# A change to a kernel

A Trainium2 kernel in raw Bass. Each change is traced through the code before it is run; then its result is given, and at the end why.

## The inputs

From the reference program:

~~~python
D_MODEL = 1024
BATCH = 1
SEQ = 512
DEPTH = 2
DEC_BATCH = 8
DEC_SEQ = 1
PAST_LEN = 256
PAGE_SIZE = 128
N_A = DEPTH // 2
N_B = DEPTH - N_A
HEAD_DIM = 64
N_HEADS = D_MODEL // (2 * HEAD_DIM)
QK_DIM = N_HEADS * 2 * HEAD_DIM
V_DIM = N_HEADS * 2 * HEAD_DIM
D_FF = ((8 * D_MODEL // 3 + 255) // 256) * 256
CONV_WIDTH = 31
ROPE_THETA = 10000.0
Q_BLOCK = 128
EPS = 1e-6
LAMBDA_STD = 0.1
kernel_name = "yoco_conformer_diffattn_step"
_drawn_inputs = setup_inputs
def setup_inputs(seed: int = 0) -> dict:
    key = jax.random.key(seed)
    ks = jax.random.split(key, 32)
    n_pages = PAST_LEN // PAGE_SIZE
    n_pool = (DEC_BATCH * n_pages * 5) // 4
    f32 = jnp.float32
    nrm = lambda k, shape, s: jax.random.normal(k, shape, f32) * s
    gain = lambda k, shape: 1.0 + 0.02 * jax.random.normal(k, shape, f32)
    page_table = jax.random.permutation(ks[5], n_pool)[:DEC_BATCH * n_pages]
    page_table = page_table.reshape(DEC_BATCH, n_pages).astype(jnp.int32)
    return {
        "x_prompt": nrm(ks[0], (BATCH, SEQ, D_MODEL), 1.0),
        "x_sample": nrm(ks[1], (DEC_BATCH, DEC_SEQ, D_MODEL), 1.0),
        "state_conv": nrm(ks[2], (N_A, DEC_BATCH, CONV_WIDTH - 1, D_MODEL), 0.5),
        "cache_k": nrm(ks[3], (n_pool, PAGE_SIZE, N_HEADS, 2 * HEAD_DIM), 1.0),
        "cache_v": nrm(ks[4], (n_pool, PAGE_SIZE, N_HEADS, 2 * HEAD_DIM), 1.0),
        "page_table": page_table,
        "norm_ffn": gain(ks[6], (DEPTH, 2, D_MODEL)),
        "ffn_w_in": nrm(ks[7], (DEPTH, 2, D_MODEL, 2 * D_FF), D_MODEL ** -0.5),
        "ffn_w_out": nrm(ks[8], (DEPTH, 2, D_FF, D_MODEL), D_FF ** -0.5),
        "norm_mix": gain(ks[9], (DEPTH, D_MODEL)),
        "conv_w_in": nrm(ks[10], (N_A, D_MODEL, 2 * D_MODEL), D_MODEL ** -0.5),
        "conv_b_in": nrm(ks[11], (N_A, 2 * D_MODEL), 0.02),
        "conv_dw": nrm(ks[12], (N_A, CONV_WIDTH, D_MODEL), CONV_WIDTH ** -0.5),
        "conv_dw_b": nrm(ks[13], (N_A, D_MODEL), 0.02),
        "conv_ln_g": gain(ks[14], (N_A, D_MODEL)),
        "conv_ln_b": nrm(ks[15], (N_A, D_MODEL), 0.02),
        "conv_w_out": nrm(ks[16], (N_A, D_MODEL, D_MODEL), D_MODEL ** -0.5),
        "conv_b_out": nrm(ks[17], (N_A, D_MODEL), 0.02),
        "kv_norm": gain(ks[18], (D_MODEL,)),
        "w_kv": nrm(ks[19], (D_MODEL, QK_DIM + V_DIM), D_MODEL ** -0.5),
        "w_q": nrm(ks[20], (N_B, D_MODEL, QK_DIM), D_MODEL ** -0.5),
        "lambda_q1": nrm(ks[21], (N_B, HEAD_DIM), LAMBDA_STD),
        "lambda_k1": nrm(ks[22], (N_B, HEAD_DIM), LAMBDA_STD),
        "lambda_q2": nrm(ks[23], (N_B, HEAD_DIM), LAMBDA_STD),
        "lambda_k2": nrm(ks[24], (N_B, HEAD_DIM), LAMBDA_STD),
        "subln_g": gain(ks[25], (N_B, 2 * HEAD_DIM)),
        "w_o": nrm(ks[26], (N_B, V_DIM, D_MODEL), V_DIM ** -0.5),
        "norm_final": gain(ks[27], (D_MODEL,)),
    }
def setup_inputs(seed=0):
    import zlib
    import numpy as np
    out = dict(_drawn_inputs(seed))
    spreads = {}
    factors = {'norm_ffn': 3.76,
     'norm_mix': 2.667,
     'conv_b_in': 2.754,
     'conv_ln_g': 3.259,
     'conv_ln_b': 2.867,
     'kv_norm': 2.906,
     'lambda_q1': 4.077,
     'lambda_k1': 6.874,
     'subln_g': 41.346,
     'norm_final': 9.702,
     'conv_b_out': 5.392}
    for name, (base, spread) in spreads.items():
        noise = np.random.default_rng([zlib.crc32(name.encode()), seed]).standard_normal(out[name].shape)
        drawn = base * np.exp(spread * noise) if base else spread * noise
        out[name] = __import__('jax').numpy.asarray(drawn.astype(out[name].dtype))
    for name, factor in factors.items():
        out[name] = (out[name] * factor).astype(out[name].dtype)
    return out
~~~

## The kernel

This version passes the check below. Parts that the changes do not touch are left out, as marked.

~~~python
import math
from contextlib import ExitStack
import numpy as np
import concourse.bass as bass
from concourse import mybir
from concourse.alu_op_type import AluOpType as ALU
F32 = mybir.dt.float32
F32R = mybir.dt.float32r
BF16 = mybir.dt.bfloat16
I32 = mybir.dt.int32
ACT = mybir.ActivationFunctionType
AX = mybir.AxisListType
P = 128
D = 1024
KD = D // P
SEQ = 512
NS = 8
T = SEQ + NS
# ... lines 19 to 21 left out
HEADS = 8
HD = 64
# ... lines 24 to 33 left out
NEG = -1.0e30
# ... lines 35 to 40 left out
NVEC = _at
C_ID, C_ROT, C_MASK, C_PAIR, C_EVEN, C_ODD = 0, P, 2 * P, 3 * P, 3 * P + HD, 3 * P + HD + 1
NCST = C_ODD + 1
# ... lines 44 to 50 left out
def plan(w_in, w_out, c_in, c_out, w_kv, w_q, w_o):
# ... lines 52 to 57 left out
    def square(w):
        v = w.rearrange("(k p) (m c) -> p m k c", p=P, c=P)
        return lambda g, c: v[:, 4 * g + c, :, :]
# ... lines 61 to 63 left out
    phases = (ffn(0) + [Phase("conv_in", KD, 2 * KD, 1, pair(c_in[0], 1)), Phase("conv_out", KD, KD, 1, square(c_out[0]))]
              + ffn(1) + [Phase("k", KD, KD, 1, square(w_kv[:, 0:D])), Phase("v", KD, KD, 1, square(w_kv[:, D:2 * D]))]
              + ffn(2) + [Phase("q", KD, KD, 1, square(w_q[0])), Phase("o", KD, KD, 1, square(w_o[0]))] + ffn(3))
    chunk = unit = pairs = h = sets = 0
    for ph in phases:
        ph.chunk0, ph.unit0, ph.pair0, ph.h0 = chunk, unit, pairs, h
        chunk += ph.chunks
# ... lines 71 to 73 left out
        if ph.kind in ("up", "conv_in", "k", "q"):
# ... lines 75 to 78 left out
    for a, b in zip(phases, phases[1:]):
        a.next = b
    return phases
def trunk(nc, xT, vec_d, cst_d, rope_d, lam_d, stateT, state, cache_k, cache_v, pages, w_in, w_out, c_in, c_out,
          w_kv, w_q, w_o, y_d, conv_d, new_state_d, k_d, v_d, vs_d):
    q_dram = nc.dram_tensor("q_dram", (NS, D), F32, kind="Internal").ap()
    phases = plan(w_in, w_out, c_in, c_out, w_kv, w_q, w_o)
    KIND = {}
    for ph in phases:
        KIND.setdefault(ph.kind, []).append(ph)
    last_phase = phases[-1]
    with ExitStack() as ctx:
        def sb(name, shape, dt=F32):
            return ctx.enter_context(nc.sbuf_tensor(name, shape, dt))
        def sem(name):
            return ctx.enter_context(nc.semaphore(name))
        cursor = [-(-nc.sbuf_base // 32) * 32]
        top = cursor[0]
        def place(name, shape, dt=F32, at=None):
            size = int(np.prod(shape[1:])) * (2 if dt == BF16 else 4)
            if at is None:
# ... lines 100 to 113 left out
        acc = place("acc", [P, T])
        sq = place("sq", [P, 2, T])
# ... lines 116 to 118 left out
        vec = place("vec", [P, NVEC])
        cst = place("cst", [P, NCST])
        ones_d = place("ones_d", [P, P])
        ident_b = place("ident_b", [P, P], BF16)
        mask_b = place("mask_b", [P, P], BF16)
# ... lines 124 to 142 left out
        def over(base, size, items):
            made, at = [], base
            for name, shape in items:
                made.append(place(name, shape, at=at))
                at = where[name][1]
            assert at <= base + size, (items, at - base - size)
            return made
# ... lines 150 to 187 left out
        squared = sem("squared")
        sq_used = sem("sq_used")
        acc_copied = sem("acc_copied")
        summed = sem("summed")
        mean_done = sem("mean_done")
        var_done = sem("var_done")
        var_read = sem("var_read")
        inv_made = sem("inv_made")
        spread_done = sem("spread_done")
        rstd_made = sem("rstd_made")
        inputs = sem("inputs")
# ... lines 199 to 204 stand in the diff
        sin_done = sem("sin_done")
        rope_done = sem("rope_done")
        v_turned = sem("v_turned")
        v_copied = sem("v_copied")
        vs_copied = sem("vs_copied")
        kv_out = sem("kv_out")
        out_done = sem("out_done")
        glu_done = sem("glu_done")
        tap_made = sem("tap_made")
        tap_added = sem("tap_added")
        tapped = sem("tapped")
        diag_made = sem("diag_made")
        pe_tapped = sem("pe_tapped")
        joined = sem("joined")
        conv_done = sem("conv_done")
        centred = sem("centred")
        ln_scaled = sem("ln_scaled")
# ... lines 222 to 228 stand in the diff
        qb_full = [sem(f"qb_full{s}") for s in range(2)]
        v_page_used = sem("v_page_used")
        scores_done = sem("scores_done")
        max_done = sem("max_done")
        exp_done = sem("exp_done")
        a_done = sem("a_done")
        aT_done = sem("aT_done")
        aT_copied = sem("aT_copied")
        o_done = sem("o_done")
# ... lines 238 to 240 left out
        o_hi_made = sem("o_hi_made")
        o_lo_made = sem("o_lo_made")
        kprod_done = sem("kprod_done")
        kred_done = sem("kred_done")
        d_new, d_scores, d_max, d_exp, d_weights = (sem(n) for n in ("d_new", "d_scores", "d_max", "d_exp", "d_weights"))
        d_turned, d_turned_read, d_out, d_squared, d_stat, d_normed = (
            sem(n) for n in ("d_turned", "d_turned_read", "d_out", "d_squared", "d_stat", "d_normed"))
        d_inv, d_spread = sem("d_inv"), sem("d_spread")
        d_cleared, d_av_copied, d_av_turned = sem("d_cleared"), sem("d_av_copied"), sem("d_av_turned")
# ... lines 250 to 256 stand in the diff
        def groups(engine, ph, body, first=False, last=False):
            a, b = int(first), ph.groups - int(last)
            if ph.groups <= 2:
                a = b = ph.groups
                for g in range(a):
                    body(g)
                return
            if first:
                body(0)
# ... lines 266 to 269 left out
        def wait_then_address(engine, semaphore, value):
            engine.wait_ge(semaphore, value)
            if not isinstance(value, int):
                engine.wait_ge(inputs, N_IN)
        def coming(ph, g, c):
            if c < 2:
                return ph, g, c + 2
            if isinstance(g, int) and g == ph.groups - 1:
                return (ph.next, 0, c - 2) if ph.next else None
            return ph, g + 1, c - 2
        def col(name, i):
            at = VEC[name] + i
            return vec[:, at:at + 1] if isinstance(at, int) else vec[:, bass.ds(at, 1)]
        def at(tensor, m):
            return tensor[:, m, :] if isinstance(m, int) else tensor[:, bass.ds(m, 1), :].rearrange("p a t -> p (a t)")
# ... lines 285 to 288 left out
        SUMS_BEFORE = {("down", 0): KD, ("conv_out", 0): 2 * KD, ("down", 1): 3 * KD, ("down", 2): 4 * KD,
# ... lines 290 to 294 left out
        STEPS = HEADS * (SEQ // P)
# ... lines 296 to 298 left out
        def shares(m):
            return LAST_TAPS if isinstance(m, int) and m == KD - 1 else (DVE_TAPS, POOL_TAPS, PE_TAPS)
        def diagonal(m, i):
            return diag[:, (m + i // PE_TAPS) % 2 if isinstance(m, int) else m, i % PE_TAPS, :]
        def fresh(ph):
            return ph.kind in ("up", "conv_in", "k", "q") and not (ph.kind == "up" and ph.j == 2)
        @block.sync
        def _(sp):
            def load_chunk(ph, g, c):
                n = ph.chunk0 + 4 * g + c
                if not (isinstance(n, int) and n < 4):
                    wait_then_address(sp, weights_ready, n - 3)
                dst = raw[:, c, 0:ph.tiles * P].rearrange("p (k c) -> p k c", c=P)
                sp.dma_start(dst, ph.weights(g, c)).then_inc(raw_full[c], 16)
            def page_of(i, cache):
                pg = sp.value_load(pages_s[0:1, i:i + 1], min_val=0, max_val=NPOOL - 1)
                return cache[bass.ds(pg, 1), :, :].rearrange("a t f -> (a t) f")
            def load_page(i):
                if i >= len(K_SLOTS):
                    sp.wait_ge(kprod_done, i - len(K_SLOTS) + 1)
                s = i % len(K_SLOTS)
                sp.dma_start(K_SLOTS[s], page_of(i, cache_k)).then_inc(k_page_full[s], 16)
            def load_q(b):
                if b >= 2:
                    sp.wait_ge(kprod_done, NPG * (b - 1))
                sp.dma_start(qb[:, b % 2, :], q_dram[b:b + 1, :].broadcast_to([P, D])).then_inc(qb_full[b % 2], 16)
            def load_v_page(i):
                if i == 0:
                    sp.wait_ge(kprod_done, NS * NPG)
                if i >= len(V_SLOTS):
                    sp.wait_ge(v_page_used, i - len(V_SLOTS) + 1)
# ... lines 330 to 339 stand in the diff
            sp.dma_start(lam_row[0:1, :, :], lam_d).then_inc(inputs, 16)
            sp.dma_start(pages_s[0:1, :], pages).then_inc(inputs, 16)
            load_chunk(first_chunk, 0, 2)
            load_chunk(first_chunk, 0, 3)
            for ph in phases:
                if ph.kind == "o":
                    for c in range(4):
                        load_chunk(ph, 0, c)
                    sp.wait_ge(chunk_used, ph.chunk0)
                    sp.wait_ge(rope_done, 2 * KD)
                    for i in range(NS * NPG):
                        load_page(i)
                        if i == 1:
                            sp.wait_ge(q_stored, 16)
# ... lines 354 to 358 left out
                        load_chunk(ph, 1, c)
                elif ph.kind == "conv_in":
                    for g in range(ph.groups):
                        for c in range(4):
                            load_chunk(ph, g, c)
                else:
                    groups(sp, ph, lambda g: [load_chunk(ph, g, c) for c in range(4)
                                              if not (ph is first_chunk and isinstance(g, int))], first=ph is first_chunk)
            sp.wait_ge(kv_out, N_KV_OUT)
# ... lines 368 to 374 stand in the diff
                slot = c % 2 if ph.per == 1 else c // 2
                pe.wait_ge(weights_ready, n + 1)
                if part == 0 and not (isinstance(u, int) and u < 2):
# ... lines 378 to 385 stand in the diff
                    elif ph.kind == "conv_out":
                        hi, lo, need = h_hi[:, MIX + kk], h_lo[:, MIX + kk], (h_ready, ph.h0 - KD + kk + 1)
                    elif ph.kind == "o":
                        hi, lo, need = h_hi[:, MIX + kk], h_lo[:, MIX + kk], (o_lo_made, HEADS + 1)
                    else:
                        hi, lo, need = xg_hi[:, kk], xg_lo[:, kk], (xg_ready, KD * ph.set + kk + 1)
                    if opening:
                        pe.wait_ge(*need)
                    for i, (w, m) in enumerate(((w_hi, hi), (w_hi, lo), (w_lo, hi))):
                        for s in range(2):
                            mm = nc.tensor.matmul(unit[slot][:, s, :], w[:, c % 2, k * P:(k + 1) * P],
                                                  m[:, s * HALF:(s + 1) * HALF], start=kk == 0 and i == 0,
                                                  stop=kk == ph.per * ph.tiles - 1 and i == 2)
                mm.then_inc(chunk_used, 1)
            def mean(m, src, out):
                for s in range(2):
                    mm = nc.tensor.matmul(out[:, s, :], ones_d[:, :], src[:, s * HALF:(s + 1) * HALF],
# ... lines 403 to 418 left out
            def layer_norm(made):
                tap_products(KD - 1)
                for m in range(KD - 3, KD):
                    mm = conv_mean(m)
                mm.then_inc(mean_done, 1)
                pe.wait_ge(rstd_made, made)
                for m in range(KD):
                    pe.wait_ge(squared, 2 * KD + m + 1)
                    mean(m, sq[:, m % 2, :], ps_stat).then_inc(sq_used, 1)
                pe.wait_ge(acc_copied, 1)
                for i, b in enumerate(BLOCKS):
                    mm = nc.tensor.matmul(ps_all[:, 6, i:i + 1], acc[:, b:b + P], cst[:, C_ID:C_ID + 1], start=True, stop=True)
# ... lines 431 to 436 stand in the diff
                for i, b in enumerate(BLOCKS):
                    mm = nc.tensor.matmul(ps_var[:, i:i + 1], acc[:, b:b + P], ones_d[:, 0:1], start=True, stop=True)
                mm.then_inc(var_done, 1)
            def spread(made):
                pe.wait_ge(inv_made, made)
                for i, b in enumerate(BLOCKS):
                    half, at_b = divmod(b, HALF)
                    mm = nc.tensor.matmul(ps_stat[:, half, at_b:at_b + P], inv[:, i:i + 1].broadcast_to([P, P]),
                                          cst[:, C_ID:C_ID + P], start=True, stop=True)
                mm.then_inc(spread_done, 1)
            def rotate(r, u):
# ... lines 448 to 450 left out
                for s in range(2):
                    mm = nc.tensor.matmul(ps_rot[:, s, :], cst[:, C_ROT:C_ROT + P],
                                          t_gate[:, r % 2, s * HALF:(s + 1) * HALF], start=True, stop=True)
                mm.then_inc(rot_done, 1)
            def turn_v(m):
# ... lines 456 to 460 left out
                for t in range(SEQ // P):
                    mm = nc.tensor.transpose(ps_all[:, 6, t * P:(t + 1) * P], t_gate[:, m % 2, t * P:(t + 1) * P],
                                             cst[:, C_ID:C_ID + P])
                mm.then_inc(v_turned, 1)
            def scores(s):
# ... lines 466 to 469 left out
                for c in range(2):
                    rows = slice(c * HD, (c + 1) * HD)
                    nc.tensor.matmul(ps_all[:, 2 * (s % 2) + c, 0:keys], qT[rows, h, t * P:(t + 1) * P],
                                     kT[rows, h, 0:keys], start=True, stop=False)
                for c in range(2):
                    mm = nc.tensor.matmul(ps_all[:, 2 * (s % 2) + c, keys - P:keys], ident_b[:, :], mask_b[:, :],
                                          start=False, stop=True)
                mm.then_inc(scores_done, 1)
            def turn_a(s):
                pe.wait_ge(a_done, s + 1)
                if s >= 2:
                    pe.wait_ge(aT_copied, s - 1)
                for k in range(s % (SEQ // P) + 1):
                    mm = nc.tensor.transpose(ps_all[:, 4 + s % 2, k * P:(k + 1) * P],
                                             at_n[:, s % 2, k * P:(k + 1) * P], cst[:, C_ID:C_ID + P])
                mm.then_inc(aT_done, 1)
# ... lines 486 to 495 left out
            def head_stat(h):
# ... lines 497 to 499 left out
                for t in range(SEQ // P):
                    mm = nc.tensor.matmul(ps_all[:, 7, t:t + 1], sq[:, 0, t * P:(t + 1) * P], ones_d[:, 0:1], start=True, stop=True)
                mm.then_inc(o_stat, 1)
            def head_spread(h):
                pe.wait_ge(o_inv, h + 1)
                for t in range(SEQ // P):
                    mm = nc.tensor.matmul(ps_all[:, 7, t * P:(t + 1) * P], inv[:, t:t + 1].broadcast_to([P, P]),
                                          cst[:, C_ID:C_ID + P], start=True, stop=True)
                mm.then_inc(o_spread, 1)
            def turn_q():
                for h in range(HEADS):
                    mm = nc.tensor.transpose(ps_all[0:NS, 4 + h // 4, h % 4 * P:(h % 4 + 1) * P], qT[:, h, SEQ:T],
                                             cst[:, C_ID:C_ID + P])
                mm.then_inc(q_turned, 1)
            def sample_scores():
# ... lines 515 to 517 left out
                for g in range(NPG):
                    nc.tensor.transpose(ps_all[:, 7, g * P:(g + 1) * P], s_dec[:, g].rearrange("p b j -> p (b j)"),
                                        cst[:, C_ID:C_ID + P])
                nc.tensor.matmul(ps_all[:, 7, PAST:PAST + 1], z_dec[:, :, :, :].rearrange("p b h c -> p (b h c)"),
                                 ones_d[:, 0:1], start=True, stop=True).then_inc(d_scores, 1)
            def turn_samples():
                pe.wait_ge(o_normed, TURN_AT // 4)
                pe.wait_ge(d_weights, 1)
                for g in range(NPG):
                    nc.tensor.matmul(ps_all[:, 7, g * HD:(g + 1) * HD], p_dec[:, g * P:(g + 1) * P],
                                     cst[:, C_PAIR:C_PAIR + HD], start=True, stop=True)
                nc.tensor.matmul(ps_all[:, 7, 2 * HD:3 * HD], p_dec[:, PAST:PAST + 1].broadcast_to([P, P]),
                                 cst[:, C_PAIR:C_PAIR + HD], start=True, stop=True).then_inc(d_turned, 1)
            def sample_values(i):
                b, g = divmod(i, NPG)
                weights = at_dec[:, g].rearrange("p b c -> p (b c)")[:, b * HD:(b + 1) * HD]
                pe.wait_ge(v_page_full[i % len(V_SLOTS)], 16 * (i // len(V_SLOTS) + 1))
                for c in range(2):
                    mm = nc.tensor.matmul(ps_all[0:HD, 2 + c, :], weights, V_SLOTS[i % len(V_SLOTS)][:, c * SEQ:(c + 1) * SEQ],
                                          start=i == 0, stop=i == NS * NPG - 1)
                mm.then_inc(v_page_used, 1)
            def attention():
                pe.wait_ge(rope_done, 2 * KD)
# ... lines 541 to 559 stand in the diff
                            pe.wait_ge(d_exp, 1)
                        if s == TURN_AT + 2:
                            pe.wait_ge(d_turned_read, 1)
                        head_stat(h)
                    if t == 1 and 0 <= h < HEADS:
                        head_spread(h)
                    if s == SCORES_AT:
                        sample_scores()
                    if s == TURN_AT:
                        turn_samples()
                    if s >= STEPS:
                        for i in range(*((0, 6), (6, 10), (10, NS * NPG))[s - STEPS]):
                            sample_values(i)
                pe.wait_ge(d_av_copied, 2)
                for h in range(HEADS):
                    mm = nc.tensor.matmul(ps_all[:, 0, h * NS:(h + 1) * NS], av[:, h * P:(h + 1) * P],
                                          cst[0:HD, C_ID + h:C_ID + HD:HEADS], start=True, stop=True)
                mm.then_inc(d_av_turned, 1)
                pe.wait_ge(d_squared, 1)
                nc.tensor.matmul(ps_all[0:HD, 3, 0:1], dec_sq[:, :], ones_d[:, 0:1], start=True, stop=True
                                 ).then_inc(d_stat, 1)
# ... lines 581 to 587 stand in the diff
                if fresh(ph):
                    sums += KD
# ... lines 590 to 601 stand in the diff
                        elif ph.kind == "q":
                            rotate(KD + r, Q0 + r)
                        elif ph.kind == "v" and r >= 0:
                            turn_v(r)
                        if ph.kind == "conv_in" and c % 2:
                            m = 2 * g + c // 2
                            if m >= 1:
                                tap_products(m - 1)
                            if m >= 3:
                                conv_mean(m - 3)
# ... lines 612 to 616 left out
                made += fresh(ph)
                if ph is phases[0]:
# ... lines 619 to 628 left out
                elif ph.kind == "conv_in":
                    layer_norm(made)
                    made += 1
            variance(sums + KD, (rstd_made, made))
            spread(made + 1)
        @block.scalar
        def _(act):
            squares = [0]
            def round_hi(ph, g, c):
                n = ph.chunk0 + 4 * g + c
                act.wait_ge(raw_full[c], 16 * (ph.chunk0 // 4 + g + 1))
                if not (isinstance(n, int) and n < 2):
                    act.wait_ge(chunk_used, n - 1)
                w = ph.tiles * P
                nc.scalar.activation(w_hi[:, c % 2, 0:w], raw[:, c, 0:w], ACT.Copy).then_inc(hi_made, 1)
            def ahead(ph, g, c):
                to = coming(ph, g, c)
                if to:
# ... lines 647 to 667 stand in the diff
            def up(ph):
                def body(g):
                    for q in range(2):
                        u, p = ph.unit0 + 4 * g + 2 * q, ph.pair0 + 2 * g + q
                        ahead(ph, g, 2 * q)
                        act.wait_ge(drained, u + 1)
                        nc.scalar.activation(t_act[:, q, :], t_gate[:, q, :], ACT.Silu).then_inc(act_done, 1)
                        ahead(ph, g, 2 * q + 1)
                        wait_then_address(act, drained, u + 2)
                        if isinstance(g, int) and g == 0 and q == 0 and ph.j in (1, 2):
# ... lines 678 to 681 left out
                        nc.scalar.activation(at(h_hi, 2 * g + q), t_out[:, q, :], ACT.Copy).then_inc(h_hi_made, 1)
                groups(act, ph, body, first=True, last=True)
            def residual(ph):
                key = (ph.kind, ph.j)
                sums = SUMS_BEFORE[key]
                def body(g):
                    for c in range(4):
                        ahead(ph, g, c)
                        if c % ph.per == ph.per - 1:
                            m = (4 * g + c) if ph.per == 1 else 2 * g + c // 2
                            act.wait_ge(summed, sums + m - 1)
                            wait_then_address(act, drained, ph.unit0 + m + 1)
                            if SET_AFTER[key] is not None:
                                nc.scalar.activation(at(xg_hi, m), at(x, m), ACT.Copy, scale=gain(SET_AFTER[key], m)
                                                     ).then_inc(xg_hi_made, 1)
                            slot = (c if ph.per == 1 else c // 2) % 2
                            nc.scalar.activation(sq[:, slot, :], at(x, m), ACT.Square).then_inc(squared, 1)
                groups(act, ph, body, last=True)
            def conv_in(ph):
# ... lines 701 to 704 left out
                def diagonals(m, slot, first, count):
                    v, p, _ = shares(m)
                    for i in range(first, first + count):
                        nc.scalar.activation(diagonal(slot, i), cst[:, C_ID:C_ID + P], ACT.Copy,
                                             scale=col("dw", KD * (v + p + i) + m)).then_inc(diag_made, 1)
                def body(g):
                    for q in range(2):
                        m = 2 * g + q
                        following = None if isinstance(m, int) and m == KD - 1 else (g + q, 1 - q)
                        v, count, n = shares(m)
                        act.wait_ge(glu_done, m + 1)
                        for i in range(count):
                            if following and i == MID_HI:
                                ahead(ph, following[0], 2 * following[1])
                            if following and i == MID_GATE:
                                sigmoid(*following)
                                ahead(ph, following[0], 2 * following[1] + 1)
                                if not (isinstance(m, int) and m == 0):
# ... lines 723 to 730 left out
                            elif not (isinstance(m, int) and m == 0):
                                last = POOL_TAPS - 1 - (POOL_TAPS - 1 - i) % 3
                                wait_then_address(act, tap_added, (POOL_TAPS - 1) * (m - 1) + last)
                            nc.scalar.activation(tap[:, i % 3, :], glu[:, q, j:j + SEQ], ACT.Copy,
# ... lines 735 to 740 left out
                act.wait_ge(summed, 2 * KD)
                for m in range(KD):
# ... lines 743 to 745 left out
                    nc.scalar.activation(sq[:, m % 2, :], conv[:, m, :], ACT.Square).then_inc(squared, 1)
                act.dma_start(conv_d, tail[:, :, :]).then_inc(out_done, 16)
                for m in range(KD):
# ... lines 749 to 752 left out
                    nc.scalar.activation(h_hi[:, MIX + m, :], t_act[:, m % 2, :], ACT.Copy).then_inc(h_hi_made, 1)
# ... lines 754 to 765 left out
            def store_v(m):
                act.wait_ge(v_turned, m + 1)
                nc.scalar.activation(v_tok[:, m, :], ps_all[:, 6, :], ACT.Copy).then_inc(v_copied, 1)
# ... lines 769 to 783 left out
            def attention():
# ... lines 785 to 795 left out
                nc.scalar.activation(kprod[0:NS, :].rearrange("p (a c) -> p a c", a=2), ps_all[0:NS, 4:6, :], ACT.Copy
# ... lines 797 to 800 left out
                for s in range(STEPS + 5):
                    if s + 1 < STEPS:
                        exps(s + 1)
                    if s < STEPS:
                        keys = (s % 4 + 1) * P
                        act.wait_ge(aT_done, s + 1)
                        nc.scalar.activation(aT[:, s % 2, 0:keys], ps_all[:, 4 + s % 2, 0:keys], ACT.Copy
# ... lines 808 to 813 left out
                    if t == 0 and 0 <= h < HEADS:
                        act.wait_ge(o_normed, h + 1)
                        nc.scalar.activation(h_hi[:, MIX + h, 0:SEQ], sq[:, 1, 0:SEQ], ACT.Copy, scale=sub_g[:, 0:1]
                                             ).then_inc(o_hi_made, 1)
                    h, t = divmod(s - 4, 4)
                    if t == 0 and 0 <= h < HEADS:
                        act.wait_ge(o_done, h + 1)
                        nc.scalar.activation(acc[:, 0:SEQ], ps_all[:, 6, :], ACT.Copy)
                        nc.scalar.activation(sq[:, 0, 0:SEQ], ps_all[:, 6, :], ACT.Square).then_inc(o_squared, 1)
                act.wait_ge(v_page_used, NS * NPG)
                nc.scalar.activation(av[:, SEQ:D], ps_all[0:HD, 3, :], ACT.Copy).then_inc(d_av_copied, 1)
                act.wait_ge(d_out, 2)
                nc.scalar.activation(dec_sq[:, :], dec_o[:, :], ACT.Square).then_inc(d_squared, 1)
                act.wait_ge(d_normed, 1)
                nc.scalar.activation(h_hi[:, MIX:KF, SEQ:T], dec_n[:, :].rearrange("p (h b) -> p h b", h=HEADS),
                                     ACT.Copy, scale=sub_g[:, 0:1]).then_inc(o_hi_made, 1)
            for ph in phases:
# ... lines 831 to 846 left out
        def _(dve):
# ... lines 848 to 852 left out
            made = [0]
# ... lines 854 to 864 left out
                dve.wait_ge(xg_hi_made, KD * s + m + 1)
                nc.vector.scalar_tensor_tensor(at(xg_lo, m), at(x, m), gain(s, m), at(xg_hi, m), ALU.mult, ALU.subtract
                                               ).then_inc(xg_ready, 1)
            def rms(squares=ps_var):
                made[0] += 1
                dve.wait_ge(var_done, made[0])
                nc.vector.tensor_scalar(var[:, :], squares, EPS, None, ALU.add).then_inc(var_read, 1)
                dve.wait_ge(spread_done, made[0])
                nc.vector.tensor_copy(halves(rstd[:, :]), ps_stat).then_inc(rstd_made, 1)
# ... lines 874 to 884 stand in the diff
            nc.vector.tensor_reduce(lam_s[0:1, 0:2], lam_prod[0:1, :, :], AX.X, ALU.add).then_inc(lam_step, 1)
            dve.wait_ge(lam_step, 3)
            nc.vector.tensor_scalar(lam_s[0:1, 4:5], lam_s[0:1, 3:4], lam_s[0:1, 2:3], LAM_INIT, ALU.subtract, ALU.subtract
                                    ).then_inc(lam_step, 1)
            nc.vector.tensor_scalar(sub_g[:, :], col("sub", 0), 1.0 - LAM_INIT, None, ALU.mult)
            def spread_lambda():
                dve.wait_ge(lam_step, 5)
                link(nc.vector.tensor_scalar(neglam[:, :], ps_all[:, 6, 0:1], float(D), None, ALU.mult))
                nc.vector.scalar_tensor_tensor(pairco[:, :], cst[:, C_ODD:C_ODD + 1], neglam[:, :], cst[:, C_EVEN:C_EVEN + 1],
                                               ALU.mult, ALU.add)
# ... lines 895 to 907 left out
            def residual(ph):
                s = SET_AFTER[ph.kind, ph.j]
                def body(g):
                    for c in range(4):
# ... lines 912 to 915 left out
                        if last:
                            op, by = {"down": (ALU.mult, 0.5), "o": (ALU.mult, 1.0)}.get(ph.kind) or (ALU.add, col("b_out", m))
                            xm = halves(at(x, m))
                            nc.vector.scalar_tensor_tensor(xm, unit[slot], by, xm, op, ALU.add).then_inc(drained, 1)
                        ahead(ph, g, c)
                        if last and s is not None:
                            x_lo(s, m)
                groups(dve, ph, body, last=True)
            def taps(m, q, between):
                chains = (conv[:, m, 0:SEQ] if isinstance(m, int) else conv[:, bass.ds(m, 1), 0:SEQ].rearrange("p a t -> p (a t)"),
                          conv_b[:, :])
                for j in range(shares(m)[0]):
                    if j == MID_DVE:
                        between()
                    src = glu[:, q, j:j + SEQ]
                    w = col("dw", KD * j + m)
                    out = chains[j % 2]
                    if j == 0:
                        i = nc.vector.tensor_scalar(out, src, w, col("dw_b", m), ALU.mult, ALU.add)
                    elif j == 1:
                        i = nc.vector.tensor_scalar(out, src, w, None, ALU.mult)
                    else:
                        dve.wait_ge(tapped, DVE_TAPS * m + j - 1)
                        i = nc.vector.scalar_tensor_tensor(out, src, w, out, ALU.mult, ALU.add)
                    i.then_inc(tapped, 1)
                return chains
            def finish(m, q):
                a = conv[:, m, 0:SEQ] if isinstance(m, int) else conv[:, bass.ds(m, 1), 0:SEQ].rearrange("p a t -> p (a t)")
                dve.wait_ge(pe_tapped, m + 1)
                nc.vector.tensor_tensor(a, a, ps_all[:, 4 + q, :], ALU.add).then_inc(joined, 1)
                dve.wait_ge(joined, m + 1)
                dve.wait_ge(tap_added, (POOL_TAPS - 1) * m + shares(m)[1] - 1)
                nc.vector.tensor_tensor(a, a, conv_p[:, q, :], ALU.add).then_inc(conv_done, 1)
            def conv_in(ph):
# ... lines 950 to 955 left out
                def body(g):
                    for q in range(2):
                        n, m, p = ph.chunk0 + 4 * g + 2 * q, 2 * g + q, ph.pair0 + 2 * g + q
                        following = None if isinstance(m, int) and m == KD - 1 else (g + q, 1 - q)
# ... lines 960 to 963 left out
                        nc.vector.scalar_tensor_tensor(glu[:, q, CW - 1:CW - 1 + T], t_out[:, q, :], col("b_in", m), t_act[:, q, :],
                                                       ALU.add, ALU.mult).then_inc(glu_done, 1)
# ... lines 966 to 969 left out
                        win = window[:, m] if isinstance(m, int) else window[:, bass.ds(m, 1)].rearrange("p a j b -> p (a j) b")
                        nc.vector.tensor_copy(win[:, CW - 1, :], glu[:, q, CW - 1 + SEQ:CW - 1 + T]).then_inc(win_done, 2)
                        dve.wait_ge(win_done, 4 * m + 2)
                        w = vec[:, VEC["dw"] + m:VEC["dw"] + m + KD * (CW - 1) + 1:KD] if isinstance(m, int) else \
                            vec[:, bass.ds(VEC["dw"] + m, CW, KD)]
# ... lines 975 to 978 left out
                        nc.vector.tensor_tensor(a, a, b, ALU.add)
                        cs = conv[:, m, SEQ:T] if isinstance(m, int) else conv[:, bass.ds(m, 1), SEQ:T].rearrange("p a t -> p (a t)")
                        nc.vector.tensor_reduce(cs, swin[:, :, :].rearrange("p j b -> p b j"), AX.X, ALU.add).then_inc(win_done, 1)
                        dve.wait_ge(win_done, 4 * m + 4)
                        nc.vector.tensor_scalar(cs, cs, col("dw_b", m), None, ALU.add)
                        if not (isinstance(m, int) and m == 0):
# ... lines 985 to 994 left out
                nc.vector.tensor_copy(halves(acc[:, :]), ps_stat).then_inc(acc_copied, 1)
# ... lines 996 to 1041 left out
            def attention():
# ... lines 1043 to 1047 left out
                def combine(s):
# ... lines 1049 to 1055 left out
                    nc.vector.scalar_tensor_tensor(at_n[:, e, 0:keys], pr[:, e, 0, 0:keys], rl[:, e, 0:1], pr[:, e, 1, 0:keys],
                                                   ALU.mult, ALU.add).then_inc(a_done, 1)
                def own_scores():
                    nc.vector.memset(z_dec[:, :, :, :], 0.0).then_inc(d_new, 1)
                    dve.wait_ge(d_new, 1)
                    for c in range(2):
                        rows = slice(c * HD, (c + 1) * HD)
# ... lines 1063 to 1084 left out
                for s in range(STEPS + 6):
                    if s < STEPS:
                        combine(s)
                    if s + 2 < STEPS:
                        maxima(s + 2)
                    h, t = divmod(s - 6, 4)
                    if t == 0 and 0 <= h < HEADS:
                        dve.wait_ge(o_stat, h + 1)
                        nc.vector.tensor_scalar(var[:, 0:SEQ // P], ps_all[:, 7, 0:SEQ // P], D / P, EPS, ALU.mult, ALU.add).then_inc(o_var, 1)
                    if t == 1 and 0 <= h < HEADS:
                        dve.wait_ge(o_spread, h + 1)
                        nc.vector.tensor_tensor(sq[:, 1, 0:SEQ], ps_all[:, 7, :], acc[:, 0:SEQ], ALU.mult).then_inc(o_normed, 1)
                    h, t = divmod(s - 9, 4)
                    if t == 0 and 0 <= h < HEADS:
                        dve.wait_ge(o_hi_made, h + 1)
                        nc.vector.scalar_tensor_tensor(h_lo[:, MIX + h, 0:SEQ], sq[:, 1, 0:SEQ], sub_g[:, 0:1], h_hi[:, MIX + h, 0:SEQ],
# ... lines 1101 to 1109 left out
                    if 4 <= s < 4 + NS * NPG:
                        b, g = divmod(s - 4, NPG)
                        dve.wait_ge(kprod_done, s - 3)
                        nc.vector.tensor_reduce(s_dec[:, g, b, :], kprod[:, :].rearrange("p (j d) -> p j d", d=HD), AX.X,
                                                ALU.add).then_inc(kred_done, 1)
# ... lines 1115 to 1118 left out
                nc.vector.tensor_tensor(dec_o[:, :], ps_all[:, 0, 0:HD], own[:, :], ALU.add).then_inc(d_out, 1)
                dve.wait_ge(d_stat, 1)
                nc.vector.tensor_scalar(var[0:HD, 0:1], ps_all[0:HD, 3, 0:1], D / P, EPS, ALU.mult, ALU.add).then_inc(d_inv, 1)
# ... lines 1122 to 1126 left out
            for ph in phases:
                if fresh(ph):
                    rms()
                if ph.kind == "up":
                    up(ph)
                    if ph is phases[0]:
# ... lines 1133 to 1138 left out
                        attention()
                elif ph.kind == "v":
                    v(ph)
                else:
                    residual(ph)
            rms()
            for m in range(KD):
                nc.vector.scalar_tensor_tensor(x[:, m, :], x[:, m, :], col("final", m), rstd[:, :], ALU.mult, ALU.mult
                                               ).then_inc(final_done, 1)
        @block.gpsimd
# ... lines 1149 to 1155 stand in the diff
                else:
                    pool.wait_ge(summed, sums[0])
                    i = nc.gpsimd.tensor_tensor(acc[:, :], acc[:, :], src, ALU.add)
                i.then_inc(summed, 1)
                sums[0] += 1
            def add_squares():
                for m in range(KD):
                    squares[0] += 1
                    pool.wait_ge(squared, squares[0])
                    add_tile(m, sq[:, m % 2, :])
# ... lines 1166 to 1186 left out
            def conv_in(ph):
                for m in range(KD):
                    if m >= 2:
                        pool.wait_ge(conv_done, m - 1)
                    for i in range(1, shares(m)[1]):
                        pool.wait_ge(tap_made, POOL_TAPS * m + i + 1)
                        if i == 1:
                            s = nc.gpsimd.tensor_tensor(conv_p[:, m % 2, :], tap[:, 0, :], tap[:, 1, :], ALU.add)
                        else:
                            pool.wait_ge(tap_added, (POOL_TAPS - 1) * m + i - 1)
                            s = nc.gpsimd.tensor_tensor(conv_p[:, m % 2, :], conv_p[:, m % 2, :], tap[:, i % 3, :], ALU.add)
                        s.then_inc(tap_added, 1)
                squares[0] += KD
                rms()
            def rotary(ph):
                r0, u0 = (0, K0) if ph.kind == "k" else (KD, Q0)
                cs, out = (cs_k, k_new) if ph.kind == "k" else (cs_q, qT)
                def both(r):
                    pool.wait_ge(sin_done, r + 1)
                    pool.wait_ge(cos_done, r + 1)
                    nc.gpsimd.tensor_tensor(out[:, r - r0, :], t_act[:, r % 2, :], t_out[:, r % 2, :], ALU.add
# ... lines 1208 to 1232 left out
                pool.wait_ge(kred_done, NS * NPG)
                nc.gpsimd.memset(at_dec[:, :, :, :], 0.0).then_inc(d_cleared, 1)
                for h in range(NS * NPG // 4, HEADS):
                    head_power(h)
                pool.wait_ge(d_inv, 1)
                power(1, HD).then_inc(d_inv, 1)
            def power(n, rows=P):
                return nc.gpsimd.tensor_tensor(inv[0:rows, 0:n], var[0:rows, 0:n], minus_half[0:rows, 0:n], ALU.pow)
            made = [0]
            def rms():
# ... lines 1243 to 1249 stand in the diff
                    rms()
                if ph.kind == "up":
                    up(ph)
                elif ph.kind == "conv_in":
                    conv_in(ph)
                elif ph.kind in ("k", "q"):
                    rotary(ph)
                    if ph.kind == "q":
                        attention()
# ... lines 1259 to 1262 left out
                else:
                    add_squares()
            rms()
def kernel(**inputs):
    import concourse.bacc as bacc
    from concourse.bass_utils import run_bass_kernel_spmd
    a = {k: np.ascontiguousarray(v) for k, v in inputs.items()}
# ... lines 1270 to 1277 left out
    cst = np.concatenate([np.eye(P, dtype=f32), rot, np.where(i[None, :] > i[:, None], NEG, 0.0).astype(f32),
# ... lines 1279 to 1285 left out
    ins = {
        "xT": features(np.concatenate([a["x_prompt"].reshape(SEQ, D), a["x_sample"].reshape(NS, D)])),
        "vec": np.ascontiguousarray(rows.T),
        "cst": np.ascontiguousarray(cst),
# ... lines 1290 to 1314 left out
~~~

## The check

Each version is built for the chip and then run in the instruction-level simulator with its race detector on. The run must end, and the outputs must be finite and agree with the reference within bounds. A version can fail by a data race, a semaphore race, a deadlock, NaN or inf, wrong values, a read of memory that it has not written, or a refusal by the build. The simulator fills memory that was never written with NaN and refuses most reads of bytes that still belong to an earlier tile. The race detector takes semaphore waits and drains, with what follows from them, as order. Queue order serves between TensorE's matmuls and transposes, except in the row-tile case below; on another engine it does not order a compute instruction's write after an earlier compute instruction's read, whatever the distance. It also counts as data races, when nothing orders them, two engines on one PSUM bank and 32-partition quadrant, reads included; two matmuls from different row tiles of one tiling mode into one bank and quadrant; and two Pool instructions in which different Q7 cores both read or both write the same 16 partitions, the cores being counted from each operand's start partition. A wait on an engine's compute instruction covers its earlier compute instructions. Most reads of SBUF or PSUM bytes last written under another tensor's name are refused, padding included.

## Change 1, to the kernel above

~~~diff
--- before.py
+++ after.py
@@ -199,6 +199,7 @@
         in_state = sem("in_state")
         in_rope = [sem("in_rope_k"), sem("in_rope_q")]
         const_done = sem("const_done")
+        mask_made = sem("mask_made")
         lam_step = sem("lam_step")
         rot_done = sem("rot_done")
         cos_done = sem("cos_done")
@@ -222,7 +223,8 @@
         ln_done = sem("ln_done")
         dve_self = sem("dve_self")
         in_kt, in_vt = sem("in_kt"), sem("in_vt")
-        x_in = [sem(f"x_in{i}") for i in range(2)]
+        vec_in = sem("vec_in")
+        x_in = [sem(f"x_in{i}") for i in range(4)]
         k_page_full = [sem(f"k_page_full{s}") for s in range(5)]
         v_page_full = [sem(f"v_page_full{s}") for s in range(6)]
         q_turned, q_copied, q_stored = sem("q_turned"), sem("q_copied"), sem("q_stored")
@@ -250,7 +252,7 @@
         glu_pad = sem("glu_pad")
         win_done = sem("win_done")
         final_done = sem("final_done")
-        N_IN = 16 * 4
+        N_IN = 16 * 3
         N_KV_OUT = 16 * (2 * KD + 1)
         N_OUT = 16 * (KD + 2)
         block = ctx.enter_context(nc.Block())
@@ -330,10 +332,10 @@
                 s = i % len(V_SLOTS)
                 sp.dma_start(V_SLOTS[s], page_of(i, cache_v)).then_inc(v_page_full[s], 16)
             first_chunk = phases[0]
-            sp.dma_start(vec[:, :], vec_d).then_inc(inputs, 16)
+            sp.dma_start(vec[:, :], vec_d).then_inc(vec_in, 16)
             load_chunk(first_chunk, 0, 0)
-            for i in range(2):
-                k = slice(i * KD // 2, (i + 1) * KD // 2)
+            for i in range(len(x_in)):
+                k = slice(i * KD // len(x_in), (i + 1) * KD // len(x_in))
                 sp.dma_start(x[:, k, :], xT[:, k, :]).then_inc(x_in[i], 16)
             load_chunk(first_chunk, 0, 1)
             sp.dma_start(cst[:, :], cst_d).then_inc(inputs, 16)
@@ -368,7 +370,7 @@
             sp.wait_ge(out_done, N_OUT)
         @block.tensor
         def _(pe):
-            def chunk(ph, g, c, made=None):
+            def chunk(ph, g, c, between=()):
                 n = ph.chunk0 + 4 * g + c
                 u = ph.unit0 + (4 * g + c if ph.per == 1 else 2 * g + c // 2)
                 part = c % ph.per
@@ -378,8 +380,8 @@
                     pe.wait_ge(drained, u - 1)
                 opening = isinstance(g, int) and g == 0 and c < ph.per and ph.kind != "v"
                 for k in range(ph.tiles):
-                    if made and k == 2:
-                        spread(made)
+                    if k in between:
+                        between[k]()
                     kk = part * ph.tiles + k
                     if ph.kind == "down":
                         hi, lo, need = h_hi[:, kk], h_lo[:, kk], (h_ready, ph.h0 - KF + kk + 1)
@@ -431,6 +433,9 @@
                 mm.then_inc(var_done, 1)
                 spread(made + 1)
             def variance(sums, free):
+                if not free:
+                    pe.wait_ge(inputs, N_IN)
+                    pe.wait_ge(const_done, 2)
                 pe.wait_ge(summed, sums)
                 if free:
                     pe.wait_ge(*free)
@@ -541,19 +546,19 @@
                 turn_q()
                 pe.wait_ge(drained, Q0 + KD)
                 pe.wait_ge(in_kt, 16)
-                pe.wait_ge(const_done, 4)
+                pe.wait_ge(mask_made, 2)
                 scores(0)
                 scores(1)
                 pe.wait_ge(q_copied, 1)
                 for s in range(STEPS + 3):
                     if s + 2 < STEPS:
                         scores(s + 2)
+                    if s < STEPS:
+                        turn_a(s)
                     if 1 <= s <= STEPS:
                         if s == 1:
                             pe.wait_ge(in_vt, 16)
                         values(s - 1)
-                    if s < STEPS:
-                        turn_a(s)
                     h, t = divmod(s - 5, 4)
                     if t == 0 and 0 <= h < HEADS:
                         if s == SCORES_AT + 2:
@@ -581,7 +586,6 @@
                 pe.wait_ge(d_inv, 2)
                 nc.tensor.matmul(ps_all[:, 3, 0:HD], inv[0:HD, 0:1].broadcast_to([HD, P]), cst[0:HD, C_ID:C_ID + HD],
                                  start=True, stop=True).then_inc(d_spread, 1)
-            pe.wait_ge(inputs, N_IN)
             sums = 0
             made = 0
             for ph in phases:
@@ -590,12 +594,14 @@
                 def body(g):
                     for c in range(4):
                         opening = isinstance(g, int) and g == 0
-                        chunk(ph, g, c, made + 1 if opening and c == 1 and fresh(ph) else None)
+                        if ph is phases[0] and opening and c == 1:
+                            chunk(ph, g, c, {3: lambda: variance(sums, None)})
+                            spread(made + 1)
+                        else:
+                            chunk(ph, g, c, {2: lambda: spread(made + 1)} if opening and c == 1 and fresh(ph) else ())
                         r = 4 * g + c - 1
                         if opening and c == 0:
-                            if ph is phases[0]:
-                                pe.wait_ge(const_done, 2)
-                            if fresh(ph):
+                            if fresh(ph) and ph is not phases[0]:
                                 variance(sums, (rstd_made, made) if made else None)
                         elif ph.kind == "k":
                             rotate(r, K0 + r)
@@ -647,21 +653,21 @@
                     round_hi(*to)
             def x_hi(s, m):
                 nc.scalar.activation(xg_hi[:, m, :], x[:, m, :], ACT.Copy, scale=gain(s, m)).then_inc(xg_hi_made, 1)
-            def square(sums, m, src):
-                if not (isinstance(sums + m, int) and sums + m < 2):
-                    act.wait_ge(summed, sums + m - 1)
-                nc.scalar.activation(sq[:, m % 2, :], src, ACT.Square).then_inc(squared, 1)
-            act.wait_ge(inputs, N_IN)
+            act.wait_ge(vec_in, 16)
             round_hi(phases[0], 0, 0)
             for m in range(KD):
-                if m % (KD // 2) == 0:
-                    act.wait_ge(x_in[m // (KD // 2)], 16)
+                if m % 2 == 0:
+                    act.wait_ge(x_in[m // 2], 16)
                 x_hi(0, m)
             round_hi(phases[0], 0, 1)
-            for m in range(KD):
-                square(0, m, x[:, m, :])
-            nc.scalar.activation(ident_b[:, :], cst[:, C_ID:C_ID + P], ACT.Copy).then_inc(const_done, 1)
-            nc.scalar.activation(mask_b[:, :], cst[:, C_MASK:C_MASK + P], ACT.Copy).then_inc(const_done, 1)
+            nc.scalar.activation(acc[:, :], x[:, 0, :], ACT.Square).then_inc(squared, 1)
+            for m in range(1, KD):
+                if m >= 3:
+                    act.wait_ge(summed, m - 1)
+                nc.scalar.activation(sq[:, m % 2, :], x[:, m, :], ACT.Square).then_inc(squared, 1)
+            act.wait_ge(inputs, N_IN)
+            nc.scalar.activation(ident_b[:, :], cst[:, C_ID:C_ID + P], ACT.Copy).then_inc(mask_made, 1)
+            nc.scalar.activation(mask_b[:, :], cst[:, C_MASK:C_MASK + P], ACT.Copy).then_inc(mask_made, 1)
             act.wait_ge(lam_step, 2)
             nc.scalar.activation(lam_s[0:1, 2:4], lam_s[0:1, 0:2], ACT.Exp).then_inc(lam_step, 1)
             act.dma_start(new_state_d, state[:, 1:CW - 1, :]).then_inc(out_done, 16)
@@ -874,11 +880,17 @@
                 dve.wait_ge(rstd_made, made[0])
             def scaled(out, slot):
                 return nc.vector.tensor_tensor(halves(out), unit[slot], halves(rstd[:, :]), ALU.mult)
-            dve.wait_ge(inputs, N_IN)
+            dve.wait_ge(vec_in, 16)
             split_lo(phases[0], 0, 0)
             for m in range(KD):
                 x_lo(0, m)
             split_lo(phases[0], 0, 1)
+            for m in range(1, KD):
+                dve.wait_ge(squared, m + 1)
+                if m >= 2:
+                    dve.wait_ge(summed, m)
+                nc.vector.tensor_tensor(acc[:, :], acc[:, :], sq[:, m % 2, :], ALU.add).then_inc(summed, 2 if m == 1 else 1)
+            dve.wait_ge(inputs, N_IN)
             nc.vector.tensor_tensor(lam_prod[0:1, :, :], lam_row[0:1, 0:4:2, :], lam_row[0:1, 1:4:2, :], ALU.mult
                                     ).then_inc(lam_step, 1)
             dve.wait_ge(lam_step, 1)
@@ -1149,7 +1161,7 @@
         def _(pool):
             nc.gpsimd.memset(ones_d[:, :], 1.0 / D).then_inc(const_done, 1)
             nc.gpsimd.memset(minus_half[:, :], -0.5).then_inc(const_done, 1)
-            sums, squares = [0], [0]
+            sums, squares = [KD], [KD]
             def add_tile(m, src):
                 if m == 0:
                     i = nc.gpsimd.tensor_copy(acc[:, :], src)
@@ -1243,7 +1255,6 @@
                 made[0] += 1
                 pool.wait_ge(var_read, made[0])
                 power(len(BLOCKS)).then_inc(inv_made, 1)
-            add_squares()
             for ph in phases:
                 load_for(ph)
                 if fresh(ph):
~~~

### Trace

1. Hunks in order.
 - New semaphore `mask_made`.
 - New `vec_in`; `x_in` grows from 2 to 4.
 - `N_IN` goes from 64 to 48.
 - SP: the `vec` load signals `vec_in`; `x` arrives in four slices.
 - PE `chunk`: the `made` argument becomes a dict of callbacks, `between`.
 - PE `variance`: with no `free`, it waits on `inputs` and `const_done`.
 - PE `attention`: `mask_made` 2 replaces `const_done` 4, and `turn_a(s)` moves ahead of `values(s - 1)`.
 - PE: the opening `inputs` wait goes.
 - PE body: in the first phase the variance runs inside chunk 1 at k = 3, and `spread` after chunk 1.
 - ACT: waits on `vec_in`, squares tile 0 straight into `acc`, waits on `inputs` later, and drops `square`.
 - DVE: waits on `vec_in` and takes the first sum of squares (`acc`, `summed`).
 - Pool: counters start at `KD`, and the first `add_squares()` goes.

2. Input counts. The four old increments of `inputs` were `vec`, `cst`, `lam_row` and `pages_s`, 64 in all. Three remain, so 48 is the full count and a wait on it still means that all three landed. Every user goes through `N_IN`.

3. Is `vec` read before it lands? ACT's first use is the `gain` in `x_hi`, after `act.wait_ge(vec_in, 16)`. DVE's first is `x_lo`, after `dve.wait_ge(vec_in, 16)`. No printed PE or Pool line reads `vec`. `cst` on ACT (`ident_b`) and `lam_row` on DVE are read after each engine's own `inputs` wait. SP reads `pages_s` after `rope_done`, which descends from ACT and DVE work behind that wait.

4. `x` slices. For i = 0..3, `k` is 0:2, 2:4, 4:6, 6:8. ACT waits on `x_in[m // 2]` at m = 0, 2, 4, 6, which matches. DVE reads x[m] only after `xg_hi_made`, so it is covered through ACT.

5. The new sum, by hand.
 - ACT m = 0 writes `acc` (`squared` 1), m = 1 writes sq slot 1 (2), m = 2 writes slot 0 (3). Neither slot has an earlier reader.
 - DVE m = 1 waits for `squared` 2, which also covers ACT's earlier write of `acc`; it adds slot 1 and raises `summed` to 2.
 - ACT m = 3 overwrites slot 1 after `summed` 2, which is DVE's add of m = 1.
 - DVE m = 2 waits for `squared` 3 and `summed` 2, then raises it to 3.
 - Middle: ACT m = 5 waits for 4, which add 3 gives. DVE m = 5 waits for `squared` 6 and `summed` 5.
 - Last: add 7 waits for `summed` 7 and gives 8.
 The Trainium skill's vector page warns that DVE's drain does not make a same-engine read-after-write safe. Here each add has a wait on the one before, through `dve.wait_ge(summed, m)` or, for m = 1, through ACT. The operands are SBUF fp32, all at partition 0.

6. The hand-over of `summed` to Pool. The total is 2 + 6 = 8 = `KD`, matching `sums, squares = [KD], [KD]` and `SUMS_BEFORE` ("down", 0) = `KD`. In the first residual, ACT m = 0 waits for 7 (slot 0, last read by add 6) and m = 1 for 8 (slot 1, add 7). Can Pool increment before DVE has finished? Pool's `tensor_copy` waits for `squared` 9, which ACT gives after `drained`, which DVE gives after `var_done`, which PE gives after `summed` 8. The two writers are ordered, and the same chain puts PE's read of `acc` before Pool's overwrite.

7. Pool without its first `add_squares()`. Does `power` still see `minus_half`? Pool waits on `var_read` 1, from DVE, from `var_done`, from PE, which took `pe.wait_ge(const_done, 2)`. Both memsets are complete. `load_for` merely runs sooner; its lines are left out and it has no earlier printed use to collide with.

8. PE's first phase. Chunk 0 needs only `xg_ready` and `weights_ready`, neither of which needs `cst`. Variance then reads `acc` after `summed` 8 and `ones_d` after `const_done` 2; `spread` reads `cst` after the `inputs` wait. `sums` is already 8 when the callback runs, and `made` is still 0, so `spread(1)` matches `inv_made` 1. `k in ()` is legal and false for the other chunks.

9. Does variance, with `start=True`, clear bits of the group that chunk 1 holds open? The Trainium skill's PSUM page says that the first matmul of a group clears a whole bank on the quadrants it touches, so sharing unit[1]'s bank would lose partial sums. The placement of `ps_var` is left out. The old order tests it: variance came after chunk 0, then chunk 1 wrote unit[1] for k = 0 and 1 with no wait on `var_read` while DVE could be reading `ps_var`. In one bank that is a PSUM conflict, and the old version passed, so `ps_var` is not in unit[1]'s bank. If it were in unit[0]'s, chunk 0's data would already be complete and clearing bits would leave it intact. `spread` already ran inside chunk 1 into `ps_stat`; after the chunk it is safer still.

10. Can the later `spread` deadlock? Chunk 1 needs `weights_ready` 2, from `split_lo(phases[0], 0, 1)`, before DVE's adds. The adds need ACT squares only. DVE's lambda steps wait for ACT's Exp, which waits for `lam_step` 2; neither needs PE. Then `rms` meets `var_done`, Pool powers, PE spreads after chunk 1, and DVE drains unit 0. ACT's `ahead` for chunk 2 wants `chunk_used` 1 from chunk 0. No cycle.

11. `mask_made`. It reaches 2 after both bf16 copies, and PE waits for 2 before `scores(0)`. `const_done` now ends at 2, and both printed waits on it ask for 2. Both copies come from ACT, so there is one producer.

12. Attention reorder, order of `aT`. ACT's copy s writes slot s % 2 after `aT_done` s + 1, and `values(s - 2)` is the last reader of that slot. In the new order `values(s - 2)` sits in iteration s - 1, ahead of `turn_a(s)`, so the wait still covers it. Example s = 4: `values(2)` is in iteration 3, before `turn_a(4)`. Only `values(s - 1)` is no longer covered, and it reads the other slot. The reader of bank 6 has its own wait, `o_done`.

13. Attention reorder, deadlock. `turn_a(s)` needs `combine(s)`, hence exps(s) in ACT iteration s - 1. ACT's preceding iteration s - 2 can wait on `o_done` for step s - 3, already issued by PE. DVE iteration s - 1 waits at most for `head_stat` or `head_spread` of PE iteration s - 2. Nothing `turn_a(s)` needs comes from `values(s - 1)`. At s = 0 there is no values call; at s = 32 there is no `turn_a`, and `values(31)` runs. Banks 4 and 5 are guarded by `aT_copied` s - 1 as before. The waits inside `values` are left out, but the move only puts more waits in front of it.

14. Weighing. No printed fault remains. The riskiest new access is DVE's accumulation onto the `acc` that ACT wrote, with its hand-over to Pool; `dve.wait_ge(squared, m + 1)`, `dve.wait_ge(summed, m)` and the total of 8 close it. Next is variance inside the open group, closed by the old version's own conflict condition. What is left out (`load_for`, `values`) leaves a small doubt. The forecast is a pass.

Verdict before the run: it passes the check (chance of passing: 88 in 100).

### Result

The version passed the check.

## Why change 1 passed

A near version failed with a semaphore race:

~~~text
SemaphoreRace: Activation (I-9040) increments semaphore 128:const_done from 2 to 3 and is not ordered after PE (I-1228)'s wait for it >= 2, which can be met by Pool (I-13291) (incremented it to 1), Pool (I-13292) (incremented it to 2) and also by Pool (I-13291) (incremented it to 1) and this update: on hardware the wait may pass after either.
~~~

From that version to this one:

~~~diff
--- before.py
+++ after.py
@@ -200,4 +200,5 @@
         in_rope = [sem("in_rope_k"), sem("in_rope_q")]
         const_done = sem("const_done")
+        mask_made = sem("mask_made")
         lam_step = sem("lam_step")
         rot_done = sem("rot_done")
@@ -546,5 +547,5 @@
                 pe.wait_ge(drained, Q0 + KD)
                 pe.wait_ge(in_kt, 16)
-                pe.wait_ge(const_done, 4)
+                pe.wait_ge(mask_made, 2)
                 scores(0)
                 scores(1)
@@ -666,6 +667,6 @@
                 nc.scalar.activation(sq[:, m % 2, :], x[:, m, :], ACT.Square).then_inc(squared, 1)
             act.wait_ge(inputs, N_IN)
-            nc.scalar.activation(ident_b[:, :], cst[:, C_ID:C_ID + P], ACT.Copy).then_inc(const_done, 1)
-            nc.scalar.activation(mask_b[:, :], cst[:, C_MASK:C_MASK + P], ACT.Copy).then_inc(const_done, 1)
+            nc.scalar.activation(ident_b[:, :], cst[:, C_ID:C_ID + P], ACT.Copy).then_inc(mask_made, 1)
+            nc.scalar.activation(mask_b[:, :], cst[:, C_MASK:C_MASK + P], ACT.Copy).then_inc(mask_made, 1)
             act.wait_ge(lam_step, 2)
             nc.scalar.activation(lam_s[0:1, 2:4], lam_s[0:1, 0:2], ACT.Exp).then_inc(lam_step, 1)
~~~

The easiest place to break was `const_done`. In the kernel before the change Pool's two memsets and ACT's two bf16 copies all raised it, while PE waited for 2 and later for 4.

What protected the wait for 2 there was `square`: its `act.wait_ge(summed, sums + m - 1)` waited on Pool's adds, which Pool issues after both memsets. A wait on an engine's compute instruction covers its earlier compute instructions (the check's text), so ACT's copies came after both Pool increments.

This change removes Pool's first `add_squares()` and has DVE raise `summed`. ACT's new `act.wait_ge(summed, m - 1)` therefore says nothing about Pool's memsets.

The near version kept ACT's copies on `const_done`. Its message says the `>= 2` wait can be met by both Pool increments, or by one of them and ACT's. That is the deciding rule, and it comes from the message.

Here `.then_inc(mask_made, 1)` and `pe.wait_ge(mask_made, 2)` leave Pool as the only printed producer of `const_done`. Its wait in `variance` can be met only by both memsets, so `ones_d` is written before PE reads it.

The sum itself holds because each DVE add waits for `squared` and, from m = 2, for `summed`, reaching 8 before Pool next writes `acc`.

On a chip. No chip run of this version is shown, and a pass in the simulator leaves that open.

The trace in hindsight. The forecast was right. Step 11 holds the deciding lines, with "one producer" for `mask_made`, but it never says that dropping Pool's `summed` made the old sharing unsafe; step 14 ranks other risks first.

Step 11 is false in "both printed waits on it ask for 2": after the change one printed wait on `const_done` remains, in `variance`; the body's was removed and attention's became `mask_made`. Step 13 is also too strong in "waits at most for `head_stat` or `head_spread`": the printed DVE loop waits for `o_hi_made` and `kprod_done` too, and in iteration s - 1 it calls `maxima(s + 1)`, for the step whose `scores(s + 1)` PE issues in iteration s - 1. That call still stands ahead of `turn_a(s)`, so the step's conclusion does not fall with it.

Step 9 inferred the placement of `ps_var`; steps 7 and 13 leaned on the left-out `load_for` and `values`. The pass settles those doubts for the simulator: no race, conflict or deadlock was reported.

To carry over. When a sum moves from one engine to another, check what else its semaphore waits had ordered, above all increments by several engines on one shared semaphore with a wait for a partial count.
